# A change to a kernel

A Trainium2 kernel in raw Bass. Each change is traced through the code before it is run; then its result is given, and at the end why.

## The inputs

From the reference program:

~~~python
D_MODEL = 2048
BATCH = 1
SEQ = 512
DEPTH = 2
N_MIXERS = 2
N_A_LAYERS = (DEPTH + 1) // 2
N_B_LAYERS = DEPTH // 2
EPS = 1e-6
EXPAND = 2
CHUNK = 128
A_WIDTH = EXPAND * D_MODEL
A_GROUPS = 16
A_GROUP_DIM = A_WIDTH // A_GROUPS
B_HEAD_DIM = 128
B_HEADS = D_MODEL // B_HEAD_DIM
B_WIDTH = B_HEADS * B_HEAD_DIM
Q_BLOCK = 128
FORGET_BIAS_MEAN = 3.0
kernel_name = "hybrid_gmlp_fox_interleaved"
_drawn_inputs = setup_inputs
def setup_inputs(seed: int = 0) -> dict:
    key = jax.random.key(seed)
    ks = jax.random.split(key, 13)
    f32 = jnp.float32
    x = jax.random.normal(ks[0], (BATCH, SEQ, D_MODEL), f32)
    a_norm_g = 1.0 + 0.05 * jax.random.normal(ks[1], (N_A_LAYERS, D_MODEL), f32)
    a_w_in = jax.random.normal(ks[2], (N_A_LAYERS, D_MODEL, 3 * A_WIDTH), f32) * D_MODEL ** -0.5
    a_v_norm_g = 1.0 + 0.05 * jax.random.normal(ks[3], (N_A_LAYERS, A_WIDTH), f32)
    a_w_s = jax.random.normal(ks[4], (N_A_LAYERS, A_GROUPS, CHUNK, CHUNK), f32) * CHUNK ** -0.5
    a_b_s = 1.0 + 0.1 * jax.random.normal(ks[5], (N_A_LAYERS, A_GROUPS, CHUNK), f32)
    a_w_out = jax.random.normal(ks[6], (N_A_LAYERS, A_WIDTH, D_MODEL), f32) * A_WIDTH ** -0.5
    b_norm_g = 1.0 + 0.05 * jax.random.normal(ks[7], (N_B_LAYERS, D_MODEL), f32)
    b_w_in = jax.random.normal(ks[8], (N_B_LAYERS, D_MODEL, 4 * B_WIDTH + B_HEADS), f32) * D_MODEL ** -0.5
    b_f_bias = FORGET_BIAS_MEAN + 0.5 * jax.random.normal(ks[9], (N_B_LAYERS, B_HEADS), f32)
    b_q_norm_g = 1.0 + 0.05 * jax.random.normal(ks[10], (N_B_LAYERS, B_HEAD_DIM), f32)
    b_k_norm_g = 1.0 + 0.05 * jax.random.normal(ks[11], (N_B_LAYERS, B_HEAD_DIM), f32)
    b_w_out = jax.random.normal(ks[12], (N_B_LAYERS, B_WIDTH, D_MODEL), f32) * B_WIDTH ** -0.5
    return {"x": x, "a_norm_g": a_norm_g, "a_w_in": a_w_in, "a_v_norm_g": a_v_norm_g,
            "a_w_s": a_w_s, "a_b_s": a_b_s, "a_w_out": a_w_out,
            "b_norm_g": b_norm_g, "b_w_in": b_w_in, "b_f_bias": b_f_bias,
            "b_q_norm_g": b_q_norm_g, "b_k_norm_g": b_k_norm_g, "b_w_out": b_w_out}
def setup_inputs(seed=0):
    import zlib
    import numpy as np
    out = dict(_drawn_inputs(seed))
    spreads = {}
    factors = {'a_v_norm_g': 4.413, 'b_norm_g': 3.763, 'b_q_norm_g': 7.548, 'b_k_norm_g': 8.0}
    for name, (base, spread) in spreads.items():
        noise = np.random.default_rng([zlib.crc32(name.encode()), seed]).standard_normal(out[name].shape)
        drawn = base * np.exp(spread * noise) if base else spread * noise
        out[name] = __import__('jax').numpy.asarray(drawn.astype(out[name].dtype))
    for name, factor in factors.items():
        out[name] = (out[name] * factor).astype(out[name].dtype)
    return out
~~~

## The kernel

This version passes the check below. Parts that the changes do not touch are left out, as marked.

~~~python
from contextlib import ExitStack
import concourse.bass as bass
from concourse import mybir
F32 = mybir.dt.float32
F32R = mybir.dt.float32r
BF16 = mybir.dt.bfloat16
ACT = mybir.ActivationFunctionType
ALU = mybir.AluOpType
AX = mybir.AxisListType
ds = bass.ds
P = 128
EPS = 1e-6
def build_trunk(nc, x, a_norm_g, a_w_in, a_v_norm_g, a_w_s, a_b_s, a_w_out,
                b_norm_g, b_w_in, b_f_bias, b_q_norm_g, b_k_norm_g, b_w_out, out):
    SEQ, D = x.shape[1], x.shape[2]
    NT = SEQ // P
    KC = D // P
    AW = a_w_out.shape[1]
# ... lines 19 to 21 left out
    HD = b_q_norm_g.shape[1]
    FB = 512
    HF = SEQ // 2
    NF = D // FB
    KP = KC // 2
    KY = AW // P
    VU = AW // (2 * FB)
    ZU = AW // FB
    NU = VU + ZU
    R = 4
    LEAD = R - 1
# ... lines 33 to 42 stand in the diff
    HALVES = [(1, 2), (0, 1), (0, 1), (1, 0), (2, 0), (2, 3), (3, 2), (3, 3)]
    assert all(sorted(h[s] for h, n in zip(HALVES, KIND) if n == kind) == [0, 1, 2, 3]
# ... lines 45 to 49 left out
    FORM_LOAD = [7, 8, 9, 12, 13, 14, 15, 16, 17, 20, 21, 25, 26, 27, 28, 29]
    FORM_HIGH = [9, 10, 11, 12, 13, 14, 17, 18, 22, 23, 24, 25, 26, 27, 28, 29]
    FORM_LOW = [10, 11, 12, 13, 14, 15, 18, 19, 23, 24, 25, 26, 27, 28, 29, 30]
# ... lines 53 to 57 left out
    b_f = b_w_in[0][:, 4 * D:4 * D + H].rearrange("(k p) h -> p k h", p=P)
    b_out = b_w_out[0]
    cum_dram = nc.dram_tensor("cum_rows", [H, SEQ], F32).ap()
# ... lines 61 to 68 stand in the diff
    wf_dram = nc.dram_tensor("wf_rows", [P, KC * H], F32).ap()
    vz_dram = nc.dram_tensor("vz_rows", [2, H // HG, P, NT, FB], F32).ap()
    with ExitStack() as ctx:
# ... lines 72 to 80 left out
        z2 = at("z2", 90112, [P, KP, 3, HF])
# ... lines 82 to 96 left out
        t2 = at("t2", 204800, [P, 2, FB])
        yhl = at("yhl", 0, [P, 22, 2, SEQ], F32R)
        y1_raw = at("y1_raw", 32768, [P, KP, 4 * HF])
# ... lines 100 to 102 left out
        acc = [at(f"acc{f}", (122880, 131072, 139264, 196608)[f], [P, NT, FB]) for f in range(NF)]
# ... lines 104 to 173 left out
        ps = [ctx.enter_context(nc.psum_tensor(f"ps{i}", [P, 4, 512], F32)) for i in range(2)]
        pP, pX, pY, pR = ps[0][:, 0:2, :], ps[0][:, 2:4, :], ps[1][:, 0:2, :], ps[1][:, 2:4, :]
# ... lines 176 to 184 left out
        step_done = sem("step_done")
# ... lines 186 to 203 left out
        x_loaded = [sem(f"x_loaded{s}") for s in range(3)]
        x_turned = sem("x_turned")
        z_ready = sem("z_ready")
# ... lines 207 to 210 left out
        x1h_ready = sem("x1h_ready")
        x1_ready = sem("x1_ready")
        x2h_ready = sem("x2h_ready")
        x2_ready = sem("x2_ready")
# ... lines 215 to 239 left out
        yA_out = sem("yA_out")
        yA_stored = [sem("yA_stored0"), sem("yA_stored1")]
        y_loaded = [sem("y_loaded0"), sem("y_loaded1")]
        yAh_ready = sem("yAh_ready")
        yAl_ready = sem("yAl_ready")
        made = sem("made")
        o_stored = sem("o_stored")
        acc_loaded = sem("acc_loaded")
        acc3_loaded = sem("acc3_loaded")
# ... lines 249 to 251 left out
        tile_used = sem("tile_used")
        sum_out = sem("sum_out")
# ... lines 254 to 307 left out
        def step_of(u, ph, k):
            return (u * 2 + ph) * KP + k
# ... lines 310 to 357 left out
        def is_out(u):
            return NU <= u < NS
# ... lines 360 to 366 stand in the diff
            return 4 * sum(KIND[b - 1] == "vz" for b in range(1, u - UB))
        def bank_of(h):
            if h % 2 or h == 0:
                pair, n = pR, (h + 1) // 2
# ... lines 371 to 385 left out
        def _(sp):
            def load_x(n):
# ... lines 388 to 392 left out
                sp.dma_start(stage[:, n % 3, :, :], x_t[:, :, c * 2 * P:(c + 1) * 2 * P]).then_inc(x_loaded[n % 3], 16)
            def weights(u, row):
# ... lines 395 to 401 stand in the diff
                g0, g1 = HALVES[u - UB]
                c = (0 if KIND[u - UB] == "qk" else 2 * D) + g0 * FB
                apart = D + (g1 - g0) * FB
                o = max(0, c + 2 * apart - 4 * D)
                return b_w_in[0][row:row + P, c - o:c - o + 2 * apart].rearrange("r (s c) -> r s c", s=2)[:, :, o:o + FB]
            def load_step(u, ph, k):
                g = step_of(u, ph, k)
                slot, loaded = raw_of(g), raw_wait(g)[0]
                if g >= STEPS + 3:
                    if slot_of[g] == 0 and user_of[g] < STEPS:
                        sp.wait_ge(lo_ready, B0)
# ... lines 413 to 431 left out
                else:
                    q = u * KP + k
                    sp.dma_start(slot[:, 0:4:3, :], k2).then_inc(loaded, 16)
# ... lines 435 to 451 stand in the diff
                    if k == 0:
                        for e in range(2):
# ... lines 454 to 462 stand in the diff
                    .then_inc(w_loaded[i % R], 16)
            def load2(i):
                p, f, k = i // (2 * NF), i // 2 % NF, i % 2
                row = (2 * p + k) * HD
                if i >= R:
                    sp.wait_ge(lo_ready, B0 + i - R + 1)
                sp.dma_start(w2_raw[:, i % R, :], b_out[row:row + HD, f * FB:(f + 1) * FB])\
                    .then_inc(w_loaded[i % R], 16)
            def load_acc(f):
                sp.wait_ge(step_done, step_of(NUT - 1, 1, f // 2 * 3 + 3))
# ... lines 473 to 480 left out
            for u in range(1, NS):
                for ph in range(2):
# ... lines 483 to 489 stand in the diff
                            elif k == 7:
# ... lines 491 to 495 left out
                load(i)
# ... lines 497 to 518 stand in the diff
            for u in range(UB, NUT):
                for ph in range(2):
                    for k in range(KP):
                        if step_of(u, ph, k) >= STEPS + 3:
# ... lines 523 to 539 left out
        def _(pool):
# ... lines 541 to 581 left out
            pool.wait_ge(ws_T_ready, VU)
            pool.dma_start(wsT_dram[:, 4 * VU - 4:4 * VU, :], ws_raw[:, :, :]).then_inc(ws_stored, 16)
# ... lines 584 to 614 stand in the diff
                        forms(j - 1, n)
                pool.wait_ge(y0_ready, j + 1)
                for e, buf in enumerate((cA, eU)):
                    pool.dma_start(buf[:, :, :].rearrange("p s (c d) -> p (s c d)", d=GD),
                                   v_dram[2 * j + e, :, :, :].rearrange("p c d -> p (c d)")).then_inc(v_loaded[e], 16)
                if j < NF:
                    pool.dma_start(part_dram[j, :, :, :], x_t[:, :, j * FB:(j + 1) * FB]).then_inc(o_stored, 16)
                if j == ZU - 1:
                    pool.wait_ge(o_stored, 16 * NF)
# ... lines 624 to 645 stand in the diff
                if f < NF - 1:
# ... lines 647 to 738 left out
        def _(act):
# ... lines 740 to 744 left out
            def high(u, ph, k):
# ... lines 746 to 751 left out
                elif g >= 2:
                    act.wait_ge(step_done, g - 1)
                if ph == 0 and k == 0 and not first(u):
                    act.activation(u_hi[:, u_of(g), 0:2, :], raw_of(g)[:, 0:2, :], ACT.Copy).then_inc(hi1_half, 1)
                    act.activation(u_hi[:, u_of(g), 2:4, :], raw_of(g)[:, 2:4, :], ACT.Copy).then_inc(hi1_ready, 1)
                else:
                    act.activation(u_hi[:, u_of(g), 0:n, :], raw_of(g)[:, 0:n, :], ACT.Copy).then_inc(hi1_ready, 1)
            def store_t2(u, k):
                q = u * KP + k
                act.wait_ge(t2_ready, q + 1)
                act.dma_start(t2_dram[k, :, :], t2[:, q % 2, :]).then_inc(t2_stored[q % 2], 16)
# ... lines 763 to 772 stand in the diff
                    x, z, _, _ = parts(k)
                    dst = two_at(x + 2048, z + 1024, HF), two_at(x + 1024, z + 2048, HF)
# ... lines 775 to 794 left out
            def x_high2(k):
# ... lines 796 to 800 left out
                act.activation(x2h[:, c, :].rearrange("p (s t) -> p s t", s=3), z2_of(k), ACT.Copy)\
                    .then_inc(x2h_ready, 1)
            def x_square(i):
                n = KP - 3 + i
                c = n % KP
                act.wait_ge(x_loaded[n % 3], (n // 3 + 1) * 16)
# ... lines 807 to 811 left out
            def middle_leave(u):
# ... lines 813 to 819 stand in the diff
                elif VU < u <= NU:
                    act.wait_ge(y0_ready, u - VU)
                elif is_out(u):
                    act.wait_ge(o_stored, 64 * (u - NU + 1))
# ... lines 824 to 843 left out
            def v_gate(i, b):
                buf, done, t0, n1 = buffers[b]
# ... lines 846 to 848 left out
                for t in range(2):
                    act.activation(buf[:, t, :], buf[:, t, :], ACT.Gelu_apprx_tanh,
                                   scale=rstd_a[:, t0 + t:t0 + t + 1]).then_inc(v_gelu, 1)
# ... lines 852 to 857 left out
            def z_gate(j, h):
                z, z_done, t0, _ = buffers[h]
# ... lines 860 to 872 left out
                for t in range(2):
                    ins = act.activation(m[:, t, :], m[:, t, :], ACT.Gelu_apprx_tanh,
                                         scale=rstd_a[:, t0 + t:t0 + t + 1])
                ins.then_inc(gelu_ready, 1)
            def v_scale(j, e):
                buf = (cA, eU)[e]
# ... lines 879 to 882 left out
                for c in range(NT):
                    ins = act.activation(m[:, c, :], m[:, c, :], ACT.Copy, scale=vrstd[:, c:c + 1])
                ins.then_inc(v_scaled, 1)
# ... lines 886 to 901 stand in the diff
                        .then_inc(x2h_ready, 1)
            def y_high(k):
                act.wait_ge(y_loaded[k % 2], (k // 2 + 1) * 16)
                if k == 0:
# ... lines 906 to 912 stand in the diff
            x_high1(0)
# ... lines 914 to 934 left out
            for u in range(1, NS):
                for ph in range(2):
                    for k in range(KP):
                        high(u, ph, k)
                        if ph == 0:
# ... lines 940 to 946 stand in the diff
                                    v_gate(u - 1, k - 1)
                            elif u <= NU and (k == 2 or k == 3):
                                z_gate(u - VU - 1, k - 2)
                        else:
                            if k == 0:
                                middle_leave(u)
                            if u <= VU:
                                if k == 5:
                                    act.wait_ge(ws_psum, u)
                                    act.activation(ws_raw[:, :, :], pR[:, 0, :].rearrange("p (g t) -> p g t", g=4),
                                                   ACT.Copy).then_inc(ws_T_ready, 1)
                            elif u <= NU and (k == 1 or k == 2):
                                v_scale(u - VU - 1, k - 1)
                            elif u <= NU and k == 7:
                                y_leave(u - VU - 1, 0)
# ... lines 962 to 968 stand in the diff
                    act.wait_ge(tile_used, i - R + 1)
                act.activation(w_hi[:, i % R, :], w_raw[:, i % R, :], ACT.Copy).then_inc(hi_ready, 1)
            def x_square_b(f, t):
# ... lines 972 to 981 stand in the diff
                    .then_inc(sqb_ready, 1)
            act.wait_ge(step_done, STEPS - 1)
# ... lines 984 to 998 stand in the diff
                                x_square_b(2, 2 * k - 2 + t)
# ... lines 1000 to 1026 left out
            def qk_square(n, u, i):
                buf, done, t0, _ = products_of(u)[i]
# ... lines 1029 to 1041 left out
                for t in range(2):
                    ins = act.activation(stg[:, c % 2, t, :], buf[:, t, :], ACT.Square,
                                         scale=rstd[:, t0 + t, :])
# ... lines 1045 to 1055 left out
            def v_scale_b(u, i):
                buf, done, t0, _ = products_of(u)[2 + i]
# ... lines 1058 to 1061 left out
            def z_tanh(u, i):
                buf, done, t0, _ = products_of(u)[i]
# ... lines 1064 to 1082 left out
            def forget_exp():
                act.wait_ge(f_step, 4)
                act.activation(f_abs, f_lin, ACT.Abs, bias=fb_col[0:H, :]).then_inc(f_act, 1)
                act.wait_ge(f_act, 1)
                act.activation(f_abs, f_abs, ACT.Exp, scale=-1.0).then_inc(f_act, 1)
# ... lines 1088 to 1120 left out
            for u in range(UB + 1, NUT):
                b = u - UB
                turns = KIND[b] == "vz" and KIND[b - 1] == "qk"
                for ph in range(2):
                    for k in range(KP):
                        high(u, ph, k)
                        if ph == 0:
# ... lines 1128 to 1132 left out
                            elif KIND[b - 1] == "vz":
# ... lines 1134 to 1137 left out
                                elif k == 7 and b == 2:
                                    for n in range(3):
# ... lines 1140 to 1145 stand in the diff
                            if k == 0:
                                middle_leave(u)
                            if turns and 5 <= k:
# ... lines 1149 to 1156 stand in the diff
                                elif k == 2:
# ... lines 1158 to 1216 left out
        def _(pe):
            def product(dst, hi, lo, g, pos, first, last, more=False):
                s = u_of(g)
                for t in range(2):
                    a, b = hi[:, t * P:(t + 1) * P], lo[:, t * P:(t + 1) * P]
                    pe.matmul(dst[:, t, :], a, u_hi[:, s, pos, :], start=first, stop=False, skip_group_check=more)
                    pe.matmul(dst[:, t, :], a, u_lo[:, s, pos, :], start=False, stop=False, skip_group_check=more)
                    mm = pe.matmul(dst[:, t, :], b, u_hi[:, s, pos, :], start=False, stop=last, skip_group_check=more)
                return mm
            def x1(k, s):
                return x1h[:, k, s * HF:(s + 1) * HF], x1l[:, k, s * HF:(s + 1) * HF]
            def x2(k, s):
                return x2h[:, k, s * HF:(s + 1) * HF], x2l[:, k, s * HF:(s + 1) * HF]
            def wait_pR(u):
                if u <= VU + 1 and u > 1:
                    pe.wait_ge(ws_T_ready, u - 1)
                elif VU + 1 < u <= NU + 1:
                    pe.wait_ge(yA_out, (u - VU - 1) * 2)
# ... lines 1235 to 1240 left out
            def first_half(u, k):
                g, one, end = step_of(u, 0, k), k == 0, k == KP - 1
                pe.wait_ge(lo1_ready, g + 1)
# ... lines 1244 to 1255 stand in the diff
                if one and u == UB:
# ... lines 1257 to 1264 left out
                if one and u > 0 and not first(u) and not first(u - 1):
# ... lines 1266 to 1278 stand in the diff
                    if one:
                        wait_pR(u)
                    mm = product(pR, *x1(k, a12), g, 3, one, end)
                mm.then_inc(step_done, 1)
            def second_half(u, k):
                last = u == NUT - 1
                g, one, end = step_of(u, 1, k), k == 0, k == KP - 1
# ... lines 1286 to 1295 stand in the diff
                mm = product(pP, *x2(k, 0), g, 2, False, end, True)
                if end:
# ... lines 1298 to 1379 left out
            def tile(i, S, hi, lo, start, stop):
                s = i % R
                pe.wait_ge(lo_ready, i + 1)
                for t in range(NT):
                    a, b = hi[:, t * P:(t + 1) * P], lo[:, t * P:(t + 1) * P]
                    pe.matmul(ps[S][:, t, :], a, w_hi[:, s, :], start=start, stop=False)
                    pe.matmul(ps[S][:, t, :], a, w_lo[:, s, :], start=False, stop=False)
                    mm = pe.matmul(ps[S][:, t, :], b, w_hi[:, s, :], start=False, stop=stop)
                mm.then_inc(tile_used, 1)
# ... lines 1389 to 1395 stand in the diff
                dst = pX if c < KP - 2 else pR
                for e in range(2):
                    for t in range(NT):
# ... lines 1399 to 1417 stand in the diff
                (k1, *_), (k2, *_), (q1, *_), (q2, *_) = products_of(u)
# ... lines 1419 to 1614 left out
        def _(dve):
# ... lines 1616 to 1655 left out
            def x_low1(k):
                x, zz, _, _ = parts(k)
                dve.wait_ge(x1h_ready, k + 1)
                dve.tensor_tensor(x1l[:, k, :].rearrange("p (b t) -> p b t", b=2), two_at(x, zz, 2 * HF),
                                  x1h[:, k, :].rearrange("p (b t) -> p b t", b=2).bitcast(F32), ALU.subtract)\
                    .then_inc(x1_ready, 1)
            def x_sums(k):
# ... lines 1663 to 1667 left out
                dve.scalar_tensor_tensor(z2[:, c, 0, :], z[:, 0, :], -1.0, z[:, 5, :], ALU.mult, ALU.subtract)\
                    .then_inc(s2_ready, 1)
# ... lines 1670 to 1676 stand in the diff
                                  x1h[:, c, :].rearrange("p (s t) -> p s t", s=4).bitcast(F32), ALU.subtract)\
                    .then_inc(x1_ready, 1)
            def x_sums2(k):
                x, _, _, a22 = parts(k)
                dve.wait_ge(x1_ready, k + 1)
                dve.scalar_tensor_tensor(z2_of(k)[:, 0, :], whole[:, x // 4:x // 4 + HF], -1.0, a22, ALU.mult,
                                         ALU.subtract).then_inc(s2_ready, 1)
                dve.wait_ge(s2_ready, k + 1)
                dve.scalar_tensor_tensor(z2_of(k)[:, 1, :], whole[:, x // 4 + HF:x // 4 + 2 * HF], -1.0, z2_of(k)[:, 0, :],
# ... lines 1686 to 1692 stand in the diff
            def x_stats_a():
                dve.wait_ge(sq_ready, KP * NT)
                dve.tensor_reduce(msx_a[:, 0, :], ssx8[:, :, :], AX.X, ALU.add).then_inc(means_ready, 1)
# ... lines 1696 to 1699 left out
                dve.tensor_scalar(hrstd_a[:, :], rstd_a[:, :], 0.5, None, ALU.mult).then_inc(hrstda_ready, 1)
# ... lines 1701 to 1734 left out
            def v_gain(i, b):
                buf, _, t0, n1 = buffers[b]
# ... lines 1737 to 1744 left out
            def z_silu(j, h):
                t0 = 2 * h
# ... lines 1747 to 1749 left out
            def z_times_u(j, h):
                t0 = 2 * h
# ... lines 1752 to 1758 left out
            def mix_leave(j, e):
# ... lines 1760 to 1763 left out
                m = y0[:, :, e * GD:(e + 1) * GD]
# ... lines 1765 to 1780 stand in the diff
            dve.wait_ge(rows_T, 1)
# ... lines 1782 to 1814 left out
            for u in range(1, NS):
                for k in range(KP):
# ... lines 1817 to 1826 left out
                        low(u, 0, 1)
# ... lines 1828 to 1834 stand in the diff
                        if 2 <= k <= 5:
                            v_gain(u - 1, k - 2)
                        elif u == VU and k == 6:
# ... lines 1838 to 1840 left out
                for k in range(KP):
# ... lines 1842 to 1852 left out
                    elif VU < u <= NU and (k == 3 or k == 5):
                        mix_leave(u - VU - 1, (k - 3) // 2)
# ... lines 1855 to 1871 stand in the diff
                    if f == NF - 1:
                        ins.then_inc(sum3_out, 1)
                if f < NF - 1:
                    ins.then_inc(sum_out, 1)
            def x_means():
                dve.wait_ge(sqb_ready, NF * NT)
                dve.tensor_reduce(msx[:, 0, :], ssx[:, :, :], AX.X, ALU.add).then_inc(means_ready, 1)
                dve.wait_ge(means_ready, 5)
                dve.tensor_scalar(msx[:, 1, :], msx[:, 0, :], 1.0 / D, EPS, ALU.mult, ALU.add).then_inc(means_ready, 1)
                dve.wait_ge(consts_loaded, 96)
                dve.scalar_tensor_tensor(gk_col, qg_col, -SCALE, kg_col, ALU.mult, ALU.mult).then_inc(gain_ready, 1)
            dve.wait_ge(step_done, STEPS - 1)
# ... lines 1884 to 1894 stand in the diff
                        add_out(f - 1)
# ... lines 1896 to 1950 left out
            def qk_norm(n, u, i):
                buf, _, t0, _ = products_of(u)[i]
# ... lines 1953 to 2039 left out
            for u in range(UB + 1, NUT):
# ... lines 2041 to 2043 left out
                for k in range(KP):
# ... lines 2045 to 2057 left out
                    if turns:
# ... lines 2059 to 2062 left out
                            qk_norm(n, u - 1, QK_ORDER[0])
                        elif k == 7:
# ... lines 2065 to 2071 stand in the diff
                        sums(u, 1, k + 1)
                    elif u + 1 < NUT:
# ... lines 2074 to 2185 left out
~~~

## The check

Each version is built for the chip and then run in the instruction-level simulator with its race detector on. The run must end, and the outputs must be finite and agree with the reference within bounds. A version can fail by a data race, a semaphore race, a deadlock, NaN or inf, wrong values, a read of memory that it has not written, or a refusal by the build. The simulator fills memory that was never written with NaN and refuses most reads of bytes that still belong to an earlier tile.

## Change 1, to the kernel above

~~~diff
--- before.py
+++ after.py
@@ -33,10 +33,11 @@
     assert (NT, NF, GD, HD, SEQ, KP, VU, ZU, KY) == (4, 4, 256, P, 512, 8, 4, 8, 32) and G == H == 16 == KC
     SCALE = float(HD) ** -0.5
     BIG = 1e30
-    NS = NU + D // (2 * FB)
+    NS = NU + 3
+    F0 = 2
     STEPS = NS * 2 * KP
     KB = KY - 2 * KP
-    B0 = NF * KB
+    B0 = (NF - F0) * KB
     FORM0 = 2 * KP - 3
     UB = NS
     KIND = ["qk", "vz", "qk", "vz", "qk", "vz", "vz", "qk"]
@@ -61,8 +62,7 @@
     t2_dram = nc.dram_tensor("t2_rows", [KP, P, FB], F32).ap()
     v_dram = nc.dram_tensor("v_rows", [G, P, NT, GD], F32).ap()
     wsT_dram = nc.dram_tensor("wsT_rows", [P, G, P], F32).ap()
-    yT_dram = nc.dram_tensor("yT_rows", [KB, P, SEQ], F32).ap()
-    yf_dram = nc.dram_tensor("yf_rows", [KP, P, 10, HF], F32).ap()
+    yf_dram = nc.dram_tensor("yf_rows", [2 * KP, P, 13, HF], F32).ap()
     part_dram = nc.dram_tensor("part_rows", [NF, P, NT, FB], F32).ap()
     x2_dram = nc.dram_tensor("x2_rows", [NF, P, NT, FB], F32).ap()
     qkT_dram = nc.dram_tensor("qkT_rows", [H - HG, P, 2, SEQ], F32).ap()
@@ -360,7 +360,9 @@
         def y_tile(k):
             return yhl[:, k + 8 if KP <= k < KP + 6 else k, :, :]
         def form_step(u, ph, k):
-            return step_of(u, ph, k) - step_of(NU - 1, 0, 0)
+            return step_of(u, ph, k) - step_of(NU - 1 if u <= NU else NU + 1, 0, 0)
+        def form_of(u, steps, g):
+            return (0 if u <= NU else 2 * KP) + steps.index(g)
         def turns_before(u):
             return 4 * sum(KIND[b] == "vz" and KIND[b - 1] == "qk" for b in range(1, u - UB))
         def stores_before(u):
@@ -395,7 +397,7 @@
                 if u < VU:
                     return a_v[row:row + P, u, :, :]
                 if is_out(u):
-                    c = (u - NU) * 2 * FB
+                    c, row = (u - NU) % 2 * 2 * FB, row + (u - NU) // 2 * 2 * KP * P
                     return a_out[row:row + P, c:c + 2 * FB].rearrange("r (s c) -> r s c", s=2)
                 if u < NU:
                     return a_uz[row:row + P, :, (u - VU) * FB:(u - VU + 1) * FB]
@@ -435,17 +437,22 @@
                     sp.wait_ge(t2_stored[q % 2], (q // 2 + 1) * 16)
                     sp.dma_start(slot[:, 2, :], t2_dram[k, :, :]).then_inc(loaded, 16)
             def load_form(m):
-                n, c = FORM0 + m, m % KP
+                n, c, first_c = FORM0 + m, m % KP, m // (2 * KP) * KP
                 if m == 0:
-                    sp.wait_ge(made, 4 * 192)
-                elif m >= 3:
-                    sp.wait_ge(x1h_ready if m - 3 < KP else x2h_ready, KP + (m - 3) % KP + 1)
-                sp.wait_ge(step_done, step_of(NU - 1, 0, 0) + m + 1)
-                if m < KP:
-                    sp.dma_start(y1_raw[:, c, :].rearrange("p (s t) -> p s t", s=4), yf_dram[c, :, 0:7:2, :])\
+                    sp.wait_ge(made, 4 * 160)
+                elif m == 2 * KP:
+                    sp.wait_ge(made, 7 * 160)
+                elif m == 2 * KP + 6:
+                    sp.wait_ge(made, 8 * 160)
+                if m >= 3:
+                    sp.wait_ge(x2h_ready if (m - 3) // KP % 2 else x1h_ready,
+                               KP + (m - 3) // (2 * KP) * KP + (m - 3) % KP + 1)
+                sp.wait_ge(step_done, step_of(NU - 1 + m // (2 * KP) * 2, 0, 0) + m % (2 * KP) + 1)
+                if m // KP % 2 == 0:
+                    sp.dma_start(y1_raw[:, c, :].rearrange("p (s t) -> p s t", s=4), yf_dram[first_c + c, :, 0:13:4, :])\
                         .then_inc(x_loaded[n % 3], 16)
                 else:
-                    sp.dma_start(z2[:, c, :, :], yf_dram[c, :, 7:10, :]).then_inc(x_loaded[n % 3], 16)
+                    sp.dma_start(z2[:, c, :, :], yf_dram[first_c + c, :, 9:12, :]).then_inc(x_loaded[n % 3], 16)
             def load_y(k):
                 if k < 2:
                     sp.wait_ge(t2_stored[k], NS * KP * 8)
@@ -454,9 +461,11 @@
                             sp.wait_ge(yA_stored[e], 16 * ZU)
                 else:
                     sp.wait_ge(yAl_ready, k - 1)
-                sp.dma_start(t2[:, k % 2, :], yT_dram[k, :, :]).then_inc(y_loaded[k % 2], 16)
+                o = 4 + k % 2 * 4
+                sp.dma_start(t2[:, k % 2, :].rearrange("p (h t) -> p h t", h=2), yf_dram[KP + k // 2, :, o:o + 3:2, :])\
+                    .then_inc(y_loaded[k % 2], 16)
             def load(i):
-                f, k = i // KB, 2 * KP + i % KB
+                f, k = F0 + i // KB, 2 * KP + i % KB
                 if i >= R:
                     sp.wait_ge(lo_ready, i - R + 1)
                 sp.dma_start(w_raw[:, i % R, :], a_out[k * P:(k + 1) * P, f * FB:(f + 1) * FB])\
@@ -483,7 +492,7 @@
                     for k in range(KP):
                         load_step(u, ph, k)
                         if form_step(u, ph, k) in FORM_LOAD:
-                            load_form(FORM_LOAD.index(form_step(u, ph, k)))
+                            load_form(form_of(u, FORM_LOAD, form_step(u, ph, k)))
                         if u == NS - 1 and ph == 1:
                             if k == 2 or k == 3:
                                 load_y(k - 2)
@@ -497,22 +506,26 @@
             load_y(5)
             load_y(6)
             for i in range(R, B0):
-                f, k = i // KB, i % KB
+                f, k = F0 + i // KB, i % KB
                 load(i)
-                if f == 0 and k + 3 < KB:
+                if f == F0 and k + 3 < KB:
                     load_y(k + 3)
-                if f == 0 and 4 <= k < 12:
+                if f == F0 and 4 <= k < 8:
                     if k == 4:
                         sp.wait_ge(lo1_ready, STEPS)
-                        sp.wait_ge(o_stored, 128)
-                    t, c = k % NT, (k - 4) // NT
-                    sp.dma_start(acc[c][:, t, :], part_dram[c, :, t, :]).then_inc(acc_loaded, 16)
-                elif f == 1 and k < 2 * NT:
+                        sp.wait_ge(o_stored, 192)
+                    sp.dma_start(acc[2][:, k - 4, :], part_dram[2, :, k - 4, :]).then_inc(acc3_loaded, 16)
+                elif f == F0 and 12 <= k < 16:
+                    if k == 12:
+                        sp.wait_ge(o_stored, 256)
+                    for t in (k % 2 * 2, k % 2 * 2 + 1):
+                        c = (k - 12) // 2
+                        sp.dma_start(acc[c][:, t, :], part_dram[c, :, t, :]).then_inc(acc_loaded, 16)
+                elif f == NF - 1 and k < NT:
                     if k == 0:
-                        sp.wait_ge(o_stored, 192)
+                        sp.wait_ge(acc3_loaded, 16 * NT)
                         sp.wait_ge(yA_stored[1], 16 * ZU)
-                    t, c = k % NT, 2 + k // NT
-                    sp.dma_start(acc[c][:, t, :], part_dram[c, :, t, :]).then_inc(acc3_loaded, 16)
+                    sp.dma_start(acc[3][:, k, :], part_dram[3, :, k, :]).then_inc(acc3_loaded, 16)
                 elif f == NF - 1 and k in (10, 14):
                     load_step(UB, 0, (k - 10) // 4)
             load_step(UB, 0, 2)
@@ -584,31 +597,31 @@
             pool.wait_ge(ws_stored, VU * 16)
             pool.wait_ge(v_stored, VU * 8 * 16)
             def forms(j, n):
-                pool.wait_ge(made, 192 * j + 32 * n + (32 if n > 2 else 0))
+                pool.wait_ge(made, 160 * j + 32 * n)
                 for c in (2 * j, 2 * j + 1):
                     rows_c = yf_dram[c, :, :, :]
                     if n == 0:
-                        pool.dma_start(rows_c[:, 0, :], rows_c[:, 2, :]).then_inc(made, 16)
+                        pool.dma_start(rows_c[:, 0:13:12, :], rows_c[:, 4:11:6, :]).then_inc(made, 16)
                     elif n == 1:
-                        pool.dma_start(rows_c[:, 0, :], rows_c[:, 4, :], accum_op=ALU.add).then_inc(made, 16)
+                        pool.dma_start(rows_c[:, 0:13:12, :], rows_c[:, 6:7, :].broadcast_to([P, 2, HF]),
+                                       accum_op=ALU.add).then_inc(made, 16)
                     elif n == 2:
-                        pool.dma_start(rows_c[:, 4, :], rows_c[:, 8, :], accum_op=ALU.add).then_inc(made, 16)
-                        pool.dma_start(rows_c[:, 7:10:2, :], rows_c[:, 0:1, :].broadcast_to([P, 2, HF])).then_inc(made, 16)
+                        pool.dma_start(rows_c[:, 9:12:2, :], rows_c[:, 0:1, :].broadcast_to([P, 2, HF])).then_inc(made, 16)
                     elif n == 3:
-                        pool.dma_start(rows_c[:, 7:10:2, :], rows_c[:, 8:9, :].broadcast_to([P, 2, HF]),
+                        pool.dma_start(rows_c[:, 9:12:2, :], rows_c[:, 10:11, :].broadcast_to([P, 2, HF]),
                                        accum_op=ALU.add).then_inc(made, 16)
                     else:
-                        pool.dma_start(rows_c[:, 9, :], rows_c[:, 6, :], accum_op=ALU.add).then_inc(made, 16)
+                        pool.dma_start(rows_c[:, 11, :], rows_c[:, 8, :], accum_op=ALU.add).then_inc(made, 16)
             def store_out(u, b):
                 buf, done, t0, n1 = buffers[b]
                 pool.wait_ge(done, u + 1)
-                pool.dma_start(part_dram[2 * (u - NU) + n1, :, t0:t0 + 2, :], buf[:, :, :], accum_op=ALU.add)\
+                pool.dma_start(part_dram[(u - NU) % 2 * 2 + n1, :, t0:t0 + 2, :], buf[:, :, :], accum_op=ALU.add)\
                     .then_inc(o_stored, 16)
             for j in range(ZU):
                 if j > 0:
                     pool.wait_ge(mixed, 2 * j)
                 pool.dma_start(ws_t[:, :, :], wsT_dram[:, 2 * j:2 * j + 2, :]).then_inc(wst_loaded, 16)
-                if 1 <= j <= 4:
+                if j >= 1:
                     for e in range(2):
                         pool.wait_ge(yA_stored[e], 16 * j)
                     for n in range(5):
@@ -624,22 +637,27 @@
                     store_out(NU, 0)
                 for e, buf in enumerate((cA[:, :, :], y0[:, 0:2, :])):
                     pool.wait_ge(yA_out, 2 * j + e + 1)
-                    if j < 4:
-                        pool.dma_start(yf_dram[2 * j + e, :, 2:9:2, :], buf.rearrange("p s (h t) -> p (s h) t", h=2))\
-                            .then_inc(yA_stored[e], 16)
-                    else:
-                        c = 4 * j + 2 * e - 2 * KP
-                        pool.dma_start(yT_dram[c:c + 2, :, :].rearrange("k p t -> p k t"), buf).then_inc(yA_stored[e], 16)
+                    pool.dma_start(yf_dram[2 * j + e, :, 4:11:2, :], buf.rearrange("p s (h t) -> p (s h) t", h=2))\
+                        .then_inc(yA_stored[e], 16)
             for b in (1, 3, 2):
                 store_out(NU, b)
+            for e in range(2):
+                pool.wait_ge(yA_stored[e], 16 * ZU)
+            for n in range(5):
+                forms(ZU - 1, n)
             for b in (0, 1, 3, 2):
                 store_out(NU + 1, b)
+            pool.wait_ge(o_stored, 192)
+            for b in (0, 1, 3, 2):
+                store_out(NU + 2, b)
             for i, of in enumerate((b_q_norm_g, b_k_norm_g)):
                 pool.dma_start(gains[:, i:i + 1], of.rearrange("a d -> d a")).then_inc(consts_loaded, 16)
             pool.dma_start(fb_col[0:H, :], b_f_bias.rearrange("a h -> h a")).then_inc(consts_loaded, 16)
             for f in range(NF):
-                if f < NF - 1:
-                    pool.wait_ge(sum_out, f + 1)
+                if f < F0:
+                    pool.wait_ge(acc_loaded, 16 * F0 * NT)
+                elif f < NF - 1:
+                    pool.wait_ge(sum_out, 1)
                 else:
                     pool.wait_ge(sum3_out, 2)
                 pool.dma_start(x2_dram[f, :, :, :], acc[f][:, :, :]).then_inc(x2_stored[f], 16)
@@ -763,10 +781,10 @@
             def x_leave(k):
                 act.wait_ge(x_turned, k + 1)
                 if k >= KP + 2:
-                    act.wait_ge(x1_ready, KP + k - 1)
+                    act.wait_ge(x1_ready, 2 * KP + k - 1)
                     act.wait_ge(s4_ready, k - 1)
                 if k == KP:
-                    act.wait_ge(o_stored, 192)
+                    act.wait_ge(o_stored, 256)
                 c, gain = k % KP, a_gain if k < KP else b_gain
                 turned = pX if KP <= k < 2 * KP - 2 else pR
                 if k < KP:
@@ -813,7 +831,7 @@
                 (p1, *_), _, _, (p57, *_) = products_of(u)
                 act.wait_ge(m1_done, u + 1)
                 if u == UB:
-                    act.wait_ge(x1_ready, 3 * KP)
+                    act.wait_ge(x1_ready, 4 * KP)
                     act.wait_ge(s4_ready, 2 * KP)
                 elif 0 < u <= VU:
                     act.wait_ge(v_stored, u * 128)
@@ -886,16 +904,13 @@
             def y_leave(j, e):
                 act.wait_ge(yA_psum, 2 * j + e + 1)
                 buf = (cA[:, :, :], y0[:, 0:2, :])[e]
-                if j < 4:
-                    m, turned = (a.rearrange("p s (h t) -> p (s h) t", h=2) for a in (buf, pR))
-                    act.activation(m[:, 0:4:3, :], turned[:, 0:4:3, :], ACT.Copy)
-                    act.activation(m[:, 1:3, :], turned[:, 1:3, :], ACT.Copy, scale=-1.0).then_inc(yA_out, 1)
-                else:
-                    act.activation(buf, pR, ACT.Copy).then_inc(yA_out, 1)
+                m, turned = (a.rearrange("p s (h t) -> p (s h) t", h=2) for a in (buf, pR))
+                act.activation(m[:, 0:4:3, :], turned[:, 0:4:3, :], ACT.Copy)
+                act.activation(m[:, 1:3, :], turned[:, 1:3, :], ACT.Copy, scale=-1.0).then_inc(yA_out, 1)
             def form_high(m):
                 n, c = FORM0 + m, m % KP
                 act.wait_ge(x_loaded[n % 3], (n // 3 + 1) * 16)
-                if m < KP:
+                if m // KP % 2 == 0:
                     act.activation(x1h[:, c, :], y1_raw[:, c, :], ACT.Copy).then_inc(x1h_ready, 1)
                 else:
                     act.activation(x2h[:, c, :].rearrange("p (s t) -> p s t", s=3), z2[:, c, :, :], ACT.Copy)\
@@ -906,7 +921,10 @@
                     act.wait_ge(step_done, STEPS - KP)
                 elif k == KP:
                     act.wait_ge(step_done, STEPS)
-                act.activation(y_tile(k)[:, 0, :], t2[:, k % 2, :], ACT.Copy).then_inc(yAh_ready, 1)
+                minus, plus = ((HF, 2 * HF), (0, HF))[::1 - 2 * (k % 2)]
+                act.activation(y_tile(k)[:, 0, minus[0]:minus[1]], t2[:, k % 2, minus[0]:minus[1]], ACT.Copy, scale=-1.0)
+                act.activation(y_tile(k)[:, 0, plus[0]:plus[1]], t2[:, k % 2, plus[0]:plus[1]], ACT.Copy)\
+                    .then_inc(yAh_ready, 1)
             high(0, 0, 0)
             act.wait_ge(cols_ready, 1)
             x_leave(0)
@@ -940,7 +958,7 @@
                             store_t2(u, k)
                             if k == 0:
                                 end_leave(u - 1)
-                                if u > VU + 1:
+                                if VU + 1 < u <= NU + 1:
                                     y_leave(u - VU - 2, 1)
                             elif u <= VU:
                                 if k <= 4:
@@ -962,7 +980,7 @@
                             if u == NS - 1 and k >= 2:
                                 y_high(k - 2)
                         if form_step(u, ph, k) in FORM_HIGH:
-                            form_high(FORM_HIGH.index(form_step(u, ph, k)))
+                            form_high(form_of(u, FORM_HIGH, form_step(u, ph, k)))
             def split(i):
                 act.wait_ge(w_loaded[i % R], i // R * 16 + 16)
                 if i >= R:
@@ -972,10 +990,12 @@
                 n = f * NT + t
                 if f == NF - 1:
                     act.wait_ge(sum3_out, 2)
-                else:
-                    act.wait_ge(sum_out, f + 1)
+                elif f >= F0:
+                    act.wait_ge(sum_out, 1)
+                else:
+                    act.wait_ge(acc_loaded, 16 * F0 * NT)
                 if n == 0:
-                    act.wait_ge(o_stored, 192)
+                    act.wait_ge(o_stored, 256)
                 if n >= 2:
                     act.wait_ge(sqb_ready, n - 1)
                 act.activation(junk_b[:, n % 2, :], acc[f][:, t, :], ACT.Square, accum_out=ssx[:, t, f:f + 1])\
@@ -984,15 +1004,16 @@
             for i in range(LEAD):
                 split(i)
             end_leave(NS - 1)
-            for f in range(NF):
+            for f in range(F0, NF):
                 for k in range(KB):
-                    if f * KB + k + LEAD < B0:
-                        split(f * KB + k + LEAD)
-                    if f == 0 and k + 6 < KB:
+                    i = (f - F0) * KB + k
+                    if i + LEAD < B0:
+                        split(i + LEAD)
+                    if f == F0 and k + 6 < KB:
                         y_high(k + 6)
-                    elif f == 2 and 4 <= k < 8:
+                    elif f == F0 and 12 <= k < 16:
                         for t in range(2):
-                            x_square_b((k - 4) // 2, (k - 4) % 2 * 2 + t)
+                            x_square_b((k - 12) // 2, k % 2 * 2 + t)
                     elif f == NF - 1:
                         if 1 <= k < 3:
                             for t in range(2):
@@ -1140,6 +1161,8 @@
                                         wf_high(n)
                             elif k <= 4:
                                 if b == 3 and k == 1:
+                                    forget_exp()
+                                elif b == 3 and k == 2:
                                     forget_log()
                                 qk_square(turns_before(u) // 4, u - 1, QK_ORDER[k - 1])
                         else:
@@ -1149,8 +1172,6 @@
                                 qk_turned(turns_before(u) + k - 5)
                             if b == 2 and k == 1:
                                 wf_high(3)
-                            if b == 2 and k == KP - 1:
-                                forget_exp()
                             if u == NUT - 1:
                                 if k == 1:
                                     exps(0)
@@ -1244,12 +1265,12 @@
                 if u == 0:
                     pe.wait_ge(x1_ready, k + 1)
                 elif u == UB:
-                    pe.wait_ge(x1_ready, 2 * KP + k + 1)
+                    pe.wait_ge(x1_ready, 3 * KP + k + 1)
                 elif one:
                     pe.wait_ge(eU_ready, u)
-                if u == NU:
-                    pe.wait_ge(x1_ready, KP + k + 1)
-                a11, a12 = (1, 3) if is_out(u) else (3, 1)
+                if u == NU or u == NU + 2:
+                    pe.wait_ge(x1_ready, KP + (u - NU) // 2 * KP + k + 1)
+                a11, a12, s3 = (1, 2, 3) if is_out(u) else (3, 1, 2)
                 mm = product(pP, *x1(k, a11), g, 2, one, end)
                 if end:
                     mm.then_inc(m1_done, 1)
@@ -1266,13 +1287,13 @@
                     wait_pR(u)
                     product(pR, *x1(k, a12), g, 3, one, end)
                     pe.wait_ge(c12_ready, u)
-                    product(pY, *x1(k, 2), g, 1, one, end).then_inc(step_done, 1)
+                    product(pY, *x1(k, s3), g, 1, one, end).then_inc(step_done, 1)
                     return
                 if one and u == UB:
                     pe.wait_ge(sum3_out, 1)
                 elif one and u > 0:
                     pe.wait_ge(c12_ready, u)
-                mm = product(pY, *x1(k, 2), g, 1, one, end)
+                mm = product(pY, *x1(k, s3), g, 1, one, end)
                 if end and not first(u):
                     mm.then_inc(m5_done, 1)
                 if not first(u):
@@ -1286,10 +1307,10 @@
                 pe.wait_ge(lo1_ready, g + 1)
                 if u == 0:
                     pe.wait_ge(x2_ready, k + 1)
-                elif u == NU:
-                    pe.wait_ge(x2_ready, KP + k + 1)
+                elif u == NU or u == NU + 2:
+                    pe.wait_ge(x2_ready, KP + (u - NU) // 2 * KP + k + 1)
                 elif u == UB:
-                    pe.wait_ge(x2_ready, 2 * KP + k + 1)
+                    pe.wait_ge(x2_ready, 3 * KP + k + 1)
                 a22, t1 = (1, 2) if is_out(u) else (2, 1)
                 if one:
                     pe.wait_ge(e1_ready, u + 1)
@@ -1389,7 +1410,8 @@
             def turn_x(k):
                 c = k - KP
                 if c == 0:
-                    pe.wait_ge(sum_out, NF - 1)
+                    pe.wait_ge(acc_loaded, 16 * F0 * NT)
+                    pe.wait_ge(sum_out, 1)
                 elif c == KP - 2:
                     pe.wait_ge(sum3_out, 2)
                 pe.wait_ge(z_ready, k)
@@ -1399,19 +1421,17 @@
                         o = (2 * c % 4 + e) * P
                         mm = pe.transpose(dst[:, e, t * P:(t + 1) * P], acc[c // 2][:, t, o:o + P], ident[:, :])
                 mm.then_inc(x_turned, 1)
-            for f in range(NF):
-                if f == 0:
+            for f in range(F0, NF):
+                if f == F0:
                     pe.wait_ge(eU_ready, NS)
                     pe.wait_ge(c21_ready, NS)
-                elif f == 1:
+                else:
                     pe.wait_ge(c12_ready, NS)
                     pe.wait_ge(c11_ready, NS)
-                else:
-                    pe.wait_ge(sum_out, f - 1)
                 for k in range(KB):
-                    if f == 0:
+                    if f == F0:
                         pe.wait_ge(yAl_ready, k + 1)
-                    tile(f * KB + k, f % 2, y_tile(k)[:, 0, :], y_tile(k)[:, 1, :], k == 0, k == KB - 1)
+                    tile((f - F0) * KB + k, f % 2, y_tile(k)[:, 0, :], y_tile(k)[:, 1, :], k == 0, k == KB - 1)
                     if f == NF - 1 and 2 <= k < 14 and k % 2 == 0:
                         turn_x(KP + (k - 2) // 2)
             def turn_head(h, u, dst):
@@ -1670,7 +1690,7 @@
                 dve.wait_ge(s2_ready, k + 1)
                 dve.scalar_tensor_tensor(z2[:, c, 1, :], z[:, 1, :], -1.0, z2[:, c, 0, :], ALU.mult, ALU.subtract)\
                     .then_inc(s4_ready, 1)
-                dve.wait_ge(x1h_ready, KP + k + 1)
+                dve.wait_ge(x1h_ready, 2 * KP + k + 1)
                 if c >= KP - 2:
                     dve.wait_ge(tile_used, B0)
                 dve.tensor_tensor(x1l[:, c, :].rearrange("p (s t) -> p s t", s=4), z[:, 0:4, :],
@@ -1686,7 +1706,7 @@
                                          ALU.mult, ALU.subtract).then_inc(s4_ready, 1)
             def x_low2(k):
                 c = k % KP
-                dve.wait_ge(x2h_ready, k + 1 if k < KP else KP + k + 1)
+                dve.wait_ge(x2h_ready, k + 1 if k < KP else 2 * KP + k + 1)
                 dve.tensor_tensor(x2l[:, c, :].rearrange("p (s t) -> p s t", s=3), z2_of(k),
                                   x2h[:, c, :].rearrange("p (s t) -> p s t", s=3).bitcast(F32), ALU.subtract)\
                     .then_inc(x2_ready, 1)
@@ -1765,16 +1785,20 @@
                 dve.scalar_tensor_tensor(m, pR_c, bs_col[:, g:g + 1], m, ALU.add, ALU.mult).then_inc(y_ready, 1)
             def y_low(k):
                 dve.wait_ge(yAh_ready, k + 1)
-                dve.tensor_tensor(y_tile(k)[:, 1, :], t2[:, k % 2, :], y_tile(k)[:, 0, :].bitcast(F32), ALU.subtract)\
+                minus, plus = ((HF, 2 * HF), (0, HF))[::1 - 2 * (k % 2)]
+                hi, lo, t = y_tile(k)[:, 0, :].bitcast(F32), y_tile(k)[:, 1, :], t2[:, k % 2, :]
+                dve.scalar_tensor_tensor(lo[:, minus[0]:minus[1]], t[:, minus[0]:minus[1]], -1.0,
+                                         hi[:, minus[0]:minus[1]], ALU.mult, ALU.subtract)
+                dve.tensor_tensor(lo[:, plus[0]:plus[1]], t[:, plus[0]:plus[1]], hi[:, plus[0]:plus[1]], ALU.subtract)\
                     .then_inc(yAl_ready, 1)
             def form_low(m):
-                c = m % KP
-                if m < KP:
-                    dve.wait_ge(x1h_ready, KP + c + 1)
+                c, n = m % KP, KP + m // (2 * KP) * KP + m % KP + 1
+                if m // KP % 2 == 0:
+                    dve.wait_ge(x1h_ready, n)
                     dve.tensor_tensor(x1l[:, c, :], y1_raw[:, c, :], x1h[:, c, :].bitcast(F32), ALU.subtract)\
                         .then_inc(x1_ready, 1)
                 else:
-                    dve.wait_ge(x2h_ready, KP + c + 1)
+                    dve.wait_ge(x2h_ready, n)
                     dve.tensor_tensor(x2l[:, c, :].rearrange("p (s t) -> p s t", s=3), z2[:, c, :, :],
                                       x2h[:, c, :].rearrange("p (s t) -> p s t", s=3).bitcast(F32), ALU.subtract)\
                         .then_inc(x2_ready, 1)
@@ -1828,7 +1852,7 @@
                     elif k > 1:
                         low(u, 0, k)
                     if form_step(u, 0, k) in FORM_LOW:
-                        form_low(FORM_LOW.index(form_step(u, 0, k)))
+                        form_low(form_of(u, FORM_LOW, form_step(u, 0, k)))
                     if k == 0:
                         continue
                     if u <= VU:
@@ -1855,17 +1879,14 @@
                     if u == NS - 1 and k >= 2:
                         y_low(k - 2)
                     if form_step(u, 1, k) in FORM_LOW:
-                        form_low(FORM_LOW.index(form_step(u, 1, k)))
+                        form_low(form_of(u, FORM_LOW, form_step(u, 1, k)))
             def split(i):
                 dve.wait_ge(hi_ready, i + 1)
                 dve.tensor_tensor(w_lo[:, i % R, :], w_raw[:, i % R, :], w_hi[:, i % R, :].bitcast(F32),
                                   ALU.subtract).then_inc(lo_ready, 1)
             def add_out(f):
-                dve.wait_ge(tile_used, (f + 1) * KB)
-                if f == 0:
-                    dve.wait_ge(acc_loaded, 16 * 2 * NT)
-                elif f == 2:
-                    dve.wait_ge(acc3_loaded, 16 * 2 * NT)
+                dve.wait_ge(tile_used, (f + 1 - F0) * KB)
+                dve.wait_ge(acc3_loaded, 16 * (f + 1 - F0) * NT)
                 for b in range(2):
                     o = acc[f][:, 2 * b:2 * b + 2, :]
                     ins = dve.tensor_tensor(o, ps[f % 2][:, 2 * b:2 * b + 2, :], o, ALU.add)
@@ -1884,11 +1905,12 @@
             for i in range(LEAD):
                 split(i)
             sums_end(NS - 1)
-            for f in range(NF):
+            for f in range(F0, NF):
                 for k in range(KB):
-                    if f * KB + k + LEAD < B0:
-                        split(f * KB + k + LEAD)
-                    if f == 0:
+                    i = (f - F0) * KB + k
+                    if i + LEAD < B0:
+                        split(i + LEAD)
+                    if f == F0:
                         if k + 6 < KB:
                             y_low(k + 6)
                     elif k == 0:
@@ -2065,7 +2087,7 @@
                             qk_norm(n, u - 1, QK_ORDER[1])
                     elif KIND[b - 1] == "vz" and 4 <= k <= 5:
                         z_half(u - 1, k - 4)
-                    if b == 3 and k == 1:
+                    if b == 3 and k == 3:
                         forget_sums()
                 for k in range(KP):
                     if k + 1 < KP:
~~~

### Trace

1. Inventory, in diff order.
- Constants: `NS = NU + 3` = 15, `F0 = 2`, `STEPS` = 240, `B0` = 2*16 = 32.
- DRAM: `yT_dram` goes; `yf_dram` becomes 16 chunks of 13 planes.
- `form_step` gets a second origin, and `form_of` and `weights` row/column selection change.
- SP: `load_form`, `load_y`, `load`, and the `acc` loads with their semaphores.
- Pool: `forms` planes and `made` counts, `store_out` target, stores of `NU + 2`, `x2_dram` waits.
- ACT: `x_leave`, `middle_leave`, `y_leave`, `form_high`, `y_high`, `x_square_b`, `forget_exp`/`forget_log` places.
- PE: x1/x2 waits, `a12`/`s3`, tile loop over f = 2, 3, and `turn_x`.
- DVE: `x_sums`, `x_low2`, `y_low`, `form_low`, `add_out`, and `forget_sums` place.

2. Plane arithmetic. The store writes planes 4, 6, 8, 10 = A, -B, -C, D. Stage 0 copies 4 to 0 and 10 to 12; stage 1 adds 6 to both. So 0 = A-B and 12 = D-B. Stages 2 to 4 give 9 = A-B+D, and 11 = that plus plane 8 = A-B+D-C. `0:13:4` loads [A-B, A, -C, D-B]; the old `0:7:2` loaded [A-B, A, D-B, -C]. Are the products still paired? `a11, a12, s3 = 1, 2, 3` replaces 1, 3, 2, so -C still meets position 3 and D-B position 1. Planes 9, 10, 11 replace 7, 8, 9 with the same values. Values agree.

3. `made`. Each j issues 5*2 DMAs = 160; stage n waits `160 * j + 32 * n`, exactly everything earlier. j = 0: 0, 32, ..., 128; j = 7: 1120 to 1248; end 1280. `load_form(0)` waits 640 for chunks 0 to 7. m = 16 waits 1120 (chunks up to 13), and m = 22 reads chunk 14 after 1280. The Trainium skill's DMA page asks for the full completion count between a DMA and its dependent; these totals supply it.

4. Second forms overwrite x1/x2 while `NU + 1` computes. m = 16 waits `step_done` of `step_of(13,0,0) + 1`, m = 23 of `+ 8`, m = 24 of `+ 9` (first x2 step), m = 31 of `+ 16`. Each is the last reader of its chunk. `y1_raw[:, 0]` was read by `form_low(0)` before unit 12, which those steps imply. Slot counts: n = 13+16 = 29 up to 44, contiguous modulo 3.

5. Counters. `x1h_ready` goes 8, 16, 24, then 32. m = 19 waits x1h 8+8+0+1 = 17; m = 31 waits x2h 8+8+4+1 = 21. PE at unit 14 waits x1 16+k+1, and at `UB` 24+k+1. `x_sums` at k = 8 waits 25, `x_low2` 25, and `middle_leave(UB)` 32. `x_leave(10)` waits 25, which is the increment from k = 8. All match.

6. Can the late forms and early y tiles block? At unit 14, ACT phase 1 k = 2 runs `y_high(0)`, waiting for `STEPS - KP`. Phase 0 needs only x1 chunks, whose last form stage is step 19. x2 chunk 4 is rounded at step 26, after `y_high(0)`, and is needed at PE step 28. SP's `load_form(31)` at step 29 needs that rounding. No cycle appears in the printed lines; the middle `load_y` calls are left out.

7. y tiles. `load_y(0)` takes planes 4, 6; `load_y(1)` takes 8, 10. Even k negates the second half, odd k the first, matching -B and -C. `y_low` forms -t - hi on the same half. No form stage now writes planes 4 to 10, so these reads see the stored values. Tiles 0 to 7 wait for `STEPS - KP`, and tiles 8 on wait for `STEPS`, which covers tiles 14 and 15 over `y1_raw`. t2 is released by `yAl_ready`, incremented after both DVE halves.

8. Output accumulation. Parts 0..3 copied: `o_stored` 64. Unit 12 adds columns 0/1 (128), unit 13 adds 2/3 (192), unit 14 adds 0/1 again (256) with rows shifted by 2048. Pool waits 192 before the last four, so the repeated accumulates are ordered. ACT `middle_leave(13)` waits 128 and `middle_leave(14)` waits 192, matching buffer reuse. `y_leave` bounded by `u <= NU + 1` ends at j = 7, e = 1.

9. acc loads. Part 2 loads at i = 4..7 after 192, four increments to 64 on `acc3_loaded`. Parts 0/1 load at i = 12..15 after 256: (c0: t0,1), (c0: t2,3), (c1: t0,1), (c1: t2,3), total 128 on `acc_loaded`. Part 3 waits for 64 before adding to the same semaphore, so `add_out(2)` at 64 is unambiguous and `add_out(3)` waits 128. Could `acc[2]` at 139264 to 147456 still hold a leave buffer of unit 14? Its load waits `lo1_ready` at STEPS and only 192 stores. The buffer addresses are left out, so this stays undecided; the 8192-byte spacing of acc0 to acc2 fits raw slots, which `lo1_ready` frees.

10. ACT at f = 2, k = 12 waits for `acc_loaded` 128. SP must reach i = 15: `load(15)` needs `lo_ready` 12, and `load_y(15)` needs `yAl_ready` 14, from DVE k = 7. Both precede ACT k = 12's need. Squares run (0; t0..3), (1; t0..3), then f = 2, keeping `sqb_ready` in order.

11. PSUM. f = 2 uses `ps[0]` after `eU_ready` and `c21_ready`; f = 3 uses `ps[1]` after `c12_ready` and `c11_ready`. `turn_x` writes `pX` in `ps[0]` during f = 3: `sum_out` >= 1 means `add_out(2)` has read it. `pR` waits for `sum3_out` 2. This respects the skill's PSUM rule of guarding by bank.

12. Unit 14's first `pR` use has no `yA_out` term in `wait_pR`. Unit 1 likewise has no transpose term, so the ordinary leaving waits must serve both; those lines are left out.

13. Forget gate: exp then log on ACT at b = 3, k = 1 and 2, sums on DVE at k = 3. Producer order is kept, since each moves later and exp still precedes log. Its consumer is not printed.

14. Weighing. Values, counts and bank waits close. The riskiest new access is the early `acc[2]` load, covered by `sp.wait_ge(lo1_ready, STEPS)` together with `o_stored` 192 as far as the printed lines go. The most plausible hidden fault is an overlap there, or a slot mapping that shifts with STEPS. The forecast is a pass.

Verdict before the run: it passes the check (chance of passing: 75 in 100).

### Result

The version passed the check.

## Why change 1 passed

A near version failed with a data race:

~~~text
PsumBankConflict: PSUM bank conflict (core 0): PE WRITE(ps0) and the earlier DVE READ(ps0) both use PSUM bank 2, partitions 0-31, and nothing orders them: the earlier instruction is DVE instruction #901 and engine PE is only synchronized with DVE instructions through #898.
Prior Instruction I-18857 : DVE TensorTensor out=[dt.float32@acc2_77_set+1024:[[2048, 128], [1, 1024]]] in=[dt.float32@ps0_set+1024:[[2048, 128], [1, 1024]], dt.float32@acc2_77_set+1024:[[2048, 128], [1, 1024]]] op=AluOpType.add  update:S[sum_out]++1
[cut]
~~~

From that version to this one:

~~~diff
--- before.py
+++ after.py
@@ -1412,5 +1412,4 @@
                 if c == 0:
                     pe.wait_ge(acc_loaded, 16 * F0 * NT)
-                elif c == 2 * F0:
                     pe.wait_ge(sum_out, 1)
                 elif c == KP - 2:
~~~

The easiest place to break was the first transpose into `pX`. `turn_x` runs in the f = 3 loop from k = 2 and, at c = 0, writes `pX`, which is `ps[0][:, 2:4, :]`, banks 2 and 3. The f = 2 tiles filled `ps[0]`, and `add_out(2)` reads it through `ps[f % 2][:, 2 * b:2 * b + 2, :]`; its b = 1 half is those two banks. `pe.wait_ge(sum_out, 1)` at c = 0 orders the two, because `sum_out` rises only on the second add.

The near version kept that wait for `elif c == 2 * F0:`, c = 4, where `acc[2]` is first transposed. That serves the operand but leaves the destination bare at c = 0. Its message fits: DVE #901 reads `ps0_set+1024`, adds into `acc2` and updates `sum_out`, while PE, synchronized only through #898, writes bank 2. The message does not print the PE instruction; the `turn_x` write at c = 0 is likely.

Before the change, `pe.wait_ge(sum_out, NF - 1)` at c = 0 covered both uses. The deciding rule, one bank touched by two engines needs an order, is stated by the message and by the Trainium skill's PSUM page. Chip behaviour of the near version: not run.

The trace in hindsight. The forecast was right. Step 11 decided it: it ties `pX` in `ps[0]` to `sum_out` >= 1 after `add_out(2)`.

Step 7 is false in "No form stage now writes planes 4 to 10": stages 2 and 3 write `9:12:2`, planes 9 and 11. The planes left alone are 4, 6, 8 and 10, the ones `load_y` reads, so its conclusion holds.

Steps 6, 9, 12 and 13 rest partly on left-out lines. Step 9's slot argument for `acc[2]` is a guess. The pass settles in the simulator the doubts about the `acc[2]` overlap, the middle `load_y` calls, unit 14's first `pR` use and the forget gate's consumer.

To carry over. When a change narrows or moves a semaphore wait before a PE transpose, check the PSUM banks the transpose writes against their last reader, as well as when its SBUF operand becomes ready.
